# A change to a kernel

A Trainium2 kernel in Tile for eight cores. Each change is traced through the code before it is run; then its result is given, and at the end why.

## The reference

~~~python
import math
import jax, jax.numpy as jnp
from jax import lax
import numpy as np
D_MODEL = 1024
BATCH = 1
SEQ = 4096
DEPTH = 1
D_MIX = D_MODEL
D_POOL = D_MIX // 2
D_CONV = D_MIX - D_POOL
POOL_WINDOWS = (2, 4, 8, 16)
N_POOL_GROUPS = len(POOL_WINDOWS)
POOL_GROUP_W = D_POOL // N_POOL_GROUPS
CONV_WIDTH = 31
N_CONV_GROUPS = 8
LN_EPS = 1e-5
DEEPNORM_ALPHA = (2.0 * DEPTH) ** 0.25
DEEPNORM_BETA = (8.0 * DEPTH) ** -0.25
IN_SPLITS = (D_POOL, D_POOL, 2 * D_CONV, D_CONV)
D_IN = sum(IN_SPLITS)
kernel_name = "hybrid_pool_conformer_conv_adaln_deepnorm"
def layer_norm(x, eps=LN_EPS):
    x32 = x.astype(jnp.float32)
    mu = jnp.mean(x32, axis=-1, keepdims=True)
    var = jnp.mean(jnp.square(x32 - mu), axis=-1, keepdims=True)
    return ((x32 - mu) * lax.rsqrt(var + eps)).astype(x.dtype)
def causal_multiscale_pool(u):
    b, s, _ = u.shape
    ug = u.reshape(b, s, N_POOL_GROUPS, POOL_GROUP_W).astype(jnp.float32)
    cs = jnp.cumsum(ug, axis=1)
    t = jnp.arange(1, s + 1, dtype=jnp.float32)
    outs = []
    for g, w in enumerate(POOL_WINDOWS):
        cg = cs[:, :, g]
        lagged = jnp.pad(cg[:, :-w], ((0, 0), (w, 0), (0, 0)))
        count = jnp.minimum(t, float(w))[:, None]
        outs.append((cg - lagged) / count)
    pooled = jnp.stack(outs, axis=2)
    return (pooled - ug).astype(u.dtype)
def causal_depthwise_conv(v, w_dw, b_dw):
    y = lax.conv_general_dilated(
        v, w_dw,
        window_strides=(1,),
        padding=[(CONV_WIDTH - 1, 0)],
        dimension_numbers=("NWC", "WIO", "NWC"),
        feature_group_count=v.shape[-1],
    )
    return y + b_dw
def setup_float32(seed: int = 0) -> dict:
    key = jax.random.key(0)
    ks = jax.random.split(key, 20)
    f32 = jnp.float32
    nrm = lambda k, shape, s: (jax.random.normal(k, shape, f32) * s)
    inputs = {
        "x": nrm(ks[0], (BATCH, SEQ, D_MODEL), 1.0),
        "c": nrm(ks[1], (BATCH, D_MODEL), 1.0),
        "w_ada": nrm(ks[2], (D_MODEL, 3 * D_MODEL), 0.5 * D_MODEL ** -0.5),
        "b_ada": nrm(ks[3], (3 * D_MODEL,), 0.01),
        "w_in": nrm(ks[4], (D_MODEL, D_IN), D_MODEL ** -0.5),
        "b_in": nrm(ks[5], (D_IN,), 0.01),
        "w_pool": nrm(ks[6], (N_POOL_GROUPS, POOL_GROUP_W, POOL_GROUP_W), DEEPNORM_BETA * POOL_GROUP_W ** -0.5),
        "b_pool": nrm(ks[7], (N_POOL_GROUPS, POOL_GROUP_W), 0.01),
        "ls_pool": 1.0 + nrm(ks[8], (D_POOL,), 0.02),
        "w_dw": nrm(ks[9], (CONV_WIDTH, 1, D_CONV), CONV_WIDTH ** -0.5),
        "b_dw": nrm(ks[10], (D_CONV,), 0.01),
        "ln_conv_g": 1.0 + nrm(ks[11], (D_CONV,), 0.02),
        "ln_conv_b": nrm(ks[12], (D_CONV,), 0.01),
        "w_pw": nrm(ks[13], (D_CONV, D_CONV), DEEPNORM_BETA * D_CONV ** -0.5),
        "b_pw": nrm(ks[14], (D_CONV,), 0.01),
        "w_out": nrm(ks[15], (D_MIX, D_MODEL), DEEPNORM_BETA * D_MIX ** -0.5),
        "b_out": nrm(ks[16], (D_MODEL,), 0.01),
        "ln_post_g": 1.0 + nrm(ks[17], (D_MODEL,), 0.02),
        "ln_post_b": nrm(ks[18], (D_MODEL,), 0.01),
    }
    return inputs
def reference_float32(x, c, w_ada, b_ada, w_in, b_in, w_pool, b_pool, ls_pool, w_dw, b_dw,
              ln_conv_g, ln_conv_b, w_pw, b_pw, w_out, b_out, ln_post_g, ln_post_b):
    for _ in range(DEPTH):
        mod = jax.nn.silu(c) @ w_ada + b_ada
        shift, scale, gate = jnp.split(mod, 3, axis=-1)
        h = layer_norm(x) * (1.0 + scale[:, None, :]) + shift[:, None, :]
        proj = h @ w_in + b_in
        o1 = IN_SPLITS[0]
        o2 = o1 + IN_SPLITS[1]
        o3 = o2 + IN_SPLITS[2]
        u_a, z_a, glu_b, z_b = proj[..., :o1], proj[..., o1:o2], proj[..., o2:o3], proj[..., o3:]
        pooled = causal_multiscale_pool(u_a)
        y_a = jnp.einsum("bsgc,gcd->bsgd", pooled, w_pool) + b_pool
        y_a = y_a.reshape(y_a.shape[0], y_a.shape[1], D_POOL) * ls_pool * jax.nn.silu(z_a)
        v = glu_b[..., :D_CONV] * jax.nn.sigmoid(glu_b[..., D_CONV:])
        v = causal_depthwise_conv(v, w_dw, b_dw)
        v = jax.nn.silu(layer_norm(v) * ln_conv_g + ln_conv_b)
        y_b = (v @ w_pw + b_pw) * jax.nn.silu(z_b)
        y = jnp.concatenate([y_a, y_b], axis=-1) @ w_out + b_out
        x = layer_norm(DEEPNORM_ALPHA * x + gate[:, None, :] * y) * ln_post_g + ln_post_b
    return x
_first_inputs = setup_float32
def setup_float32(seed=0):
    import zlib
    import numpy as np
    out = dict(_first_inputs(seed))
    spreads = {}
    factors = {'b_ada': 8.0,
     'b_in': 8.0,
     'b_pool': 8.0,
     'ls_pool': 8.0,
     'b_dw': 8.0,
     'ln_conv_g': 8.0,
     'ln_conv_b': 8.0,
     'b_pw': 8.0,
     'b_out': 8.0,
     'ln_post_g': 2.875,
     'ln_post_b': 5.805}
    for name, (base, spread) in spreads.items():
        noise = np.random.default_rng([zlib.crc32(name.encode()), seed]).standard_normal(out[name].shape)
        drawn = base * np.exp(spread * noise) if base else spread * noise
        out[name] = __import__('jax').numpy.asarray(drawn.astype(out[name].dtype))
    for name, factor in factors.items():
        out[name] = (out[name] * factor).astype(out[name].dtype)
    return out
_narrow_inputs = setup_float32
def setup_float32(seed=0):
    out = dict(_narrow_inputs(seed))
    wider = {'ls_pool': 10.66,
     'ln_conv_g': 12.0,
     'ln_conv_b': 12.0,
     'b_pw': 12.0,
     'b_out': 3.46,
     'ln_post_g': 3.25,
     'ln_post_b': 3.23}
    for name, times in wider.items():
        mean = out[name].mean()
        out[name] = (mean + times * (out[name] - mean)).astype(out[name].dtype)
    return out
_drawn_inputs = setup_float32
def setup_float32(seed=0):
    import zlib
    import numpy as np
    out = dict(_drawn_inputs(seed))
    spreads = {}
    factors = {}
    for name, (base, spread) in spreads.items():
        noise = np.random.default_rng([zlib.crc32(name.encode()), seed]).standard_normal(out[name].shape)
        drawn = base * np.exp(spread * noise) if base else spread * noise
        out[name] = __import__('jax').numpy.asarray(drawn.astype(out[name].dtype))
    for name, factor in factors.items():
        out[name] = (out[name] * factor).astype(out[name].dtype)
    return out
def setup_inputs():
    return {k: jnp.asarray(v).astype(jnp.bfloat16) for k, v in setup_float32(0).items()}
def reference(**inputs):
    out = reference_float32(**{k: v.astype(jnp.float32) for k, v in inputs.items()})
    return jax.tree.map(lambda v: v.astype(jnp.bfloat16), out)
~~~

## The kernel

This version passes the check below.

~~~python
import numpy as np
import concourse.bass as bass
import concourse.tile as tile
from concourse import mybir
from concourse.libnrt import ArmIdentity, get_dma_mask_from_physical
F32 = mybir.dt.float32
BF16 = mybir.dt.bfloat16
ACTF = mybir.ActivationFunctionType
OP = mybir.AluOpType
ET = mybir.EngineType
D = 1024
T = 512
HALO = 32
EPS = 1e-5
ALPHA = 2.0 ** 0.25
GROUPS = [list(range(8))]
def input_shard_spec():
    return {
        "w_ada": (None, ("core_a", "core_b", "hbm")),
        "b_ada": (("core_a", "core_b", "hbm"),),
    }
def kernel(tc, ins, outs):
    nc = tc.nc
    out = outs[0]
    x = ins["x"][0]
    with (
        tc.sbuf_pool(name="const", bufs=1) as cp,
        tc.sbuf_pool(name="work", bufs=2) as wp,
        tc.sbuf_pool(name="big", bufs=1) as bp,
        tc.sbuf_pool(name="stack", bufs=2) as stp,
        tc.sbuf_pool(name="small", bufs=4) as sp,
        tc.tile_pool(name="acc", bufs=4, space=bass.MemoryType.PSUM) as pp,
        tc.tile_pool(name="outp", bufs=4, space=bass.MemoryType.PSUM) as op_pool,
    ):
        pid = nc.sync.partition_id()
        with tc.manual_schedule():
            _body(tc, nc, ins, x, out, pid, cp, wp, bp, stp, sp, pp, op_pool)
def _body(tc, nc, ins, x, out, pid, cp, wp, bp, stp, sp, pp, op_pool):
    gath = cp.tile([128, 4, 7, D], BF16, name="gath")
    mall = cp.tile([128, 8, 3], F32, name="mall")
    coll = tc.collective(replica_groups=GROUPS, shared_outs=[mall[:]], sems=1)
    cc = coll.__enter__()
    (recv,) = cc.sems
    crow = gath[0:8, 3, 3, 0:128]
    nc.sync.dma_start(out=crow, in_=ins["c"][0].rearrange("(b q) -> b q", q=128))
    wada = gath[:, 0, 1:4, :].rearrange("p a d -> p (a d)").rearrange("p (k n) -> p k n", k=8)
    nc.scalar.dma_start(out=wada, in_=ins["w_ada"][:, :].rearrange("(k p) n -> p k n", p=128))
    brow = gath[0:3, 3, 3, 128:256]
    nc.scalar.dma_start(out=brow, in_=ins["b_ada"][:].rearrange("(b q) -> b q", q=128))
    xt = []
    for t in range(4):
        xx = cp.tile([128, D], BF16, name=f"x{t}")
        xt.append(xx)
    xh = gath[0:HALO, 0, 6, :]
    nc.sync.dma_start(out=xh, in_=x.rearrange("(r t) d -> r t d", r=8)[bass.ds((pid + 7) % 8, 1), T - HALO : T, :].rearrange("o t d -> (o t) d"))
    for t in range(2):
        nc.sync.dma_start(out=xt[t][:], in_=x[bass.ds(pid * T + t * 128, 128), :])
    tab = np.zeros((8, 1 + 4 * 16), np.float32)
    for r in range(8):
        tab[r, 0] = 0.0 if r == 0 else 1.0
        for g in range(4):
            w = 2 << g
            for t in range(16):
                tab[r, 1 + g * 16 + t] = (1.0 / min(t + 1, w)) if r == 0 else 1.0 / w
    tabd = nc.inline_tensor(tab, name="core_tab")
    ctab = cp.tile([128, 65], F32, name="ctab")
    nc.sync.dma_start(out=ctab[:], in_=tabd[bass.ds(pid, 1), :].rearrange("o n -> (o n)").partition_broadcast(128))
    idb = cp.tile([128, 128], BF16, name="idb")
    nc.gpsimd.memset(idb[:], 0.0)
    nc.gpsimd.affine_select(out=idb[:], in_=idb[:], compare_op=OP.not_equal, fill=1.0, base=0, pattern=[[-1, 128]], channel_multiplier=1)
    wdwr = gath[0:31, 1, 3, 0:512]
    nc.gpsimd.dma_start(out=wdwr, in_=ins["w_dw"][:, 0, :])
    vrow = gath[0:64, 3, 3, 256:384]
    offs = {}
    o = 0
    for nm, n in (("b_in", 20), ("b_dw", 4), ("b_pool", 4), ("ln_conv_g", 4), ("ln_conv_b", 4), ("b_pw", 4), ("ls_pool", 4)):
        src = ins[nm]
        src = src[:, :] if nm == "b_pool" else src[:].rearrange("(b q) -> b q", q=128)
        nc.gpsimd.dma_start(out=vrow[o : o + n, :], in_=src)
        offs[nm] = o
        o += n
    NV = o
    rev = cp.tile([31, 32], BF16, name="rev")
    nc.gpsimd.memset(rev[:], 0.0)
    nc.gpsimd.affine_select(out=rev[:], in_=rev[:], compare_op=OP.not_equal, fill=0.5, base=-30, pattern=[[1, 32]], channel_multiplier=1)
    nhalf = cp.tile([128, 8], F32, name="nhalf")
    nc.vector.memset(nhalf[:], -0.5)
    warm = cp.tile([128, 1], F32, name="warm")
    nc.scalar.activation(out=warm[:], in_=nhalf[:, 0:1], func=ACTF.Silu)
    onesf = cp.tile([128, 128], F32, name="onesf")
    nc.vector.memset(onesf[:], 1.0)
    onecol = cp.tile([128, 1], BF16, name="onecol")
    nc.vector.memset(onecol[:], 1.0 / 512.0)
    mv = cp.tile([128, 5, 2], F32, name="mv")
    nc.vector.memset(mv[:], 1.0)
    idf = cp.tile([128, 128], F32, name="idf")
    nc.vector.tensor_copy(out=idf[:], in_=idb[:])
    i32 = cp.tile([128, 32], BF16, name="i32")
    nc.vector.tensor_add(i32[:], idb[:, 0:32], idb[:, 32:64])
    nc.vector.tensor_add(i32[:], i32[:], idb[:, 64:96])
    nc.vector.tensor_add(i32[:], i32[:], idb[:, 96:128])
    pair = cp.tile([128, 128], F32, name="pair")
    nc.vector.tensor_add(pair[:, 0:64], idf[:, 0:64], idf[:, 64:128])
    nc.vector.tensor_scalar(out=pair[:, 0:64], in0=pair[:, 0:64], scalar1=0.5, scalar2=None, op0=OP.mult)
    nc.vector.tensor_copy(out=pair[:, 64:128], in_=pair[:, 0:64])
    diff = cp.tile([128, 128], F32, name="diff")
    nc.vector.tensor_sub(diff[:], idf[:], pair[:])
    s2 = cp.tile([HALO, 4], F32, name="s2")
    ctp = op_pool.tile([128, 16], BF16, name="ctp", tag="outp")
    nc.tensor.transpose(ctp[:, 0:8], crow, idb[0:8, 0:8])
    csil = cp.tile([128, 8], BF16, name="csil")
    nc.scalar.activation(out=csil[:], in_=ctp[:, 0:8], func=ACTF.Silu)
    mps = op_pool.tile([128, 3], F32, name="mps", tag="outp")
    for j in range(3):
        nc.tensor.matmul(mps[:, j : j + 1], lhsT=brow, rhs=idb[0:3, j : j + 1], start=True, stop=False)
        for k in range(8):
            nc.tensor.matmul(mps[:, j : j + 1], lhsT=wada[:, k, 128 * j : 128 * j + 128], rhs=csil[:, k : k + 1], start=False, stop=(k == 7))
    dump2 = gath[0:HALO, 2, 2, :]
    nc.scalar.activation(out=dump2, in_=xh, func=ACTF.Square, accum_out=s2[:, 1:2])
    mloc = cp.tile([128, 3], F32, name="mloc")
    nc.scalar.copy(out=mloc[:], in_=mps[:])
    stats = cp.tile([128, 5, 2, 6], F32, name="stats")
    rs = cp.tile([128, 5], F32, name="rs")
    ve = cp.tile([128, 5], F32, name="ve")
    xnh = gath[0:HALO, 1, 4, :]
    xn = [gath[:, 0, 0, :], gath[:, 1, 0, :], gath[:, 2, 0, :], gath[:, 3, 0, :]]
    def ln_stats(i):
        src, n = (xh, HALO) if i == 0 else (xt[i - 1][:], 128)
        for h in range(2):
            nc.vector.bn_stats(out=stats[0:n, i, h, :], in_=src[:, 512 * h : 512 * h + 512])
        nc.vector.bn_aggr(out=mv[0:n, i, :], in_=stats[0:n, i, :, :].rearrange("p a b -> p (a b)"))
    def ln_rstd(i0, i1):
        nc.vector.tensor_scalar(out=ve[:, i0:i1], in0=mv[:, i0:i1, 1], scalar1=EPS, scalar2=None, op0=OP.add)
        nc.gpsimd.tensor_tensor(out=rs[:, i0:i1], in0=ve[:, i0:i1], in1=nhalf[:, 0 : i1 - i0], op=OP.pow)
    def ln_norm(i):
        src, y, n = (xh, xnh, HALO) if i == 0 else (xt[i - 1][:], xn[i - 1], 128)
        nc.vector.tensor_scalar(out=y, in0=src, scalar1=mv[0:n, i, 0:1], scalar2=rs[0:n, i : i + 1], op0=OP.subtract, op1=OP.mult)
    inc = cc.remote_dma_broadcast_einops(mall[:], mloc[:], remote_sem=recv, repeat="R p f -> S p R f")
    cc.wait_inc(recv, inc, acquire=[mall[:]])
    coll.__exit__(None, None, None)
    win = cp.tile([128, 8, 2560], BF16, name="win")
    wind = ins["w_in"][:, :].rearrange("(k p) n -> p k n", p=128)
    def load_win(c0, cn):
        return nc.sync.dma_start(out=win[:, :, c0 : c0 + cn], in_=wind[:, :, c0 : c0 + cn])
    first = load_win(1536, 256)
    tc.add_manual_dep(first.ins, cc.last_trigger.ins.name, mybir.DependencyInfo(mybir.DependencyClass.Sync, mybir.DependencyReason.DATA), reason="broadcast before weights")
    load_win(1024, 256)
    load_win(1792, 256)
    load_win(1280, 256)
    for t in range(2, 4):
        nc.sync.dma_start(out=xt[t][:], in_=x[bass.ds(pid * T + t * 128, 128), :])
    load_win(0, 512)
    load_win(512, 512)
    load_win(2048, 512)
    wpool = cp.tile([128, 4, 128], BF16, name="wpool")
    wpw = cp.tile([128, 4, 512], BF16, name="wpw")
    wout = cp.tile([128, 8, D], BF16, name="wout")
    lsb = gath[:, 2, 4, 0:512]
    boutb = gath[:, 2, 3, :]
    bcast = {}
    grow = gath[0:8, 3, 4, 0:256].bitcast(F32)
    gdram = nc.dram_tensor("gate_row", [8, 128], F32)
    gate = gath[:, 1, 1:3, :].rearrange("p a d -> p (a d)").bitcast(F32)
    gbb = gath[:, 3, 1:3, :].rearrange("p a d -> p (a d)").bitcast(F32)
    def load_mid():
        nc.sync.dma_start(out=gdram[:, :], in_=grow)
        nc.sync.dma_start(out=wpool[:], in_=ins["w_pool"][:, :, :].rearrange("g c d -> c g d"))
        nc.sync.dma_start(out=lsb, in_=ins["ls_pool"][:].partition_broadcast(128))
        nc.sync.dma_start(out=boutb, in_=ins["b_out"][:].partition_broadcast(128))
        nc.sync.dma_start(out=wout[:, 0:4, :], in_=ins["w_out"][0:512, :].rearrange("(k p) n -> p k n", p=128))
        nc.sync.dma_start(out=wout[:, 4:8, :], in_=ins["w_out"][512:1024, :].rearrange("(k p) n -> p k n", p=128))
    def load_late():
        nc.sync.dma_start(out=wpw[:], in_=ins["w_pw"][:, :].rearrange("(k p) n -> p k n", p=128))
        for nm in ("ln_post_g", "ln_post_b"):
            bt = cp.tile([128, D], BF16, name=f"bc_{nm}")
            nc.sync.dma_start(out=bt[:], in_=ins[nm][:].partition_broadcast(128))
            bcast[nm] = bt
            bt2 = cp.tile([128, 512], BF16, name=f"bp_{nm}")
            for h in range(2):
                nc.sync.dma_start(out=bt2[64 * h : 64 * h + 64, :], in_=ins[nm][512 * h : 512 * h + 512].partition_broadcast(64))
            bcast[nm + "_packed"] = bt2
    dump = gath[0:HALO, 2, 1, :]
    nc.vector.tensor_scalar(out=dump, in0=xh, scalar1=-1.0 / D, scalar2=0.0, op0=OP.mult, op1=OP.add, accum_out=s2[:, 0:1])
    def bn(i, h):
        nc.vector.bn_stats(out=stats[:, i, h, :], in_=xt[i - 1][:, 512 * h : 512 * h + 512])
    def aggr(i):
        nc.vector.bn_aggr(out=mv[:, i, :], in_=stats[:, i, :, :].rearrange("p a b -> p (a b)"))
    bn(1, 0)
    nc.vector.tensor_mul(s2[:, 2:3], s2[:, 0:1], s2[:, 0:1])
    bn(1, 1)
    nc.vector.scalar_tensor_tensor(out=s2[:, 2:3], in0=s2[:, 1:2], scalar=1.0 / D, in1=s2[:, 2:3], op0=OP.mult, op1=OP.subtract)
    aggr(1)
    bn(2, 0)
    nc.vector.tensor_scalar(out=mv[0:HALO, 0, 1:2], in0=s2[:, 2:3], scalar1=0.0, scalar2=None, op0=OP.max)
    ln_rstd(0, 2)
    bn(2, 1)
    aggr(2)
    ln_rstd(2, 3)
    nc.vector.tensor_mul(s2[:, 3:4], s2[:, 0:1], rs[0:HALO, 0:1])
    nc.scalar.activation(out=xnh, in_=xh, func=ACTF.Identity, scale=rs[0:HALO, 0:1], bias=s2[:, 3:4])
    ln_norm(1)
    ln_norm(2)
    vps = op_pool.tile([128, 64], BF16, name="vps", tag="outp")
    nc.tensor.transpose(vps[:, 0:NV], vrow[0:NV, :], idb[0:NV, 0:NV])
    vcol = cp.tile([128, NV], F32, name="vcol")
    nc.scalar.copy(out=vcol[:, 0:NV], in_=vps[:, 0:NV])
    def vec(nm, b):
        return vcol[:, offs[nm] + b : offs[nm] + b + 1]
    lsp = slice(offs["ls_pool"], offs["ls_pool"] + 4)
    bpl = slice(offs["b_pool"], offs["b_pool"] + 4)
    nc.gpsimd.tensor_tensor(out=vcol[:, bpl], in0=vcol[:, bpl], in1=vcol[:, lsp], op=OP.mult)
    hbias = cp.tile([128, 4], F32, name="hbias")
    nc.scalar.mul(hbias[:], vcol[:, 12:16], 0.5)
    wps = op_pool.tile([128, 512], F32, name="wps", tag="outp")
    for i in range(6):
        nc.tensor.matmul(wps[:], lhsT=idb[:], rhs=xt[0][:, 0:512], start=True, stop=True)
    mflat = mall[:].rearrange("p r f -> p (r f)")
    shift = mflat[:, 0:8]
    scale1 = cp.tile([128, 8], F32, name="scale1")
    nc.vector.tensor_scalar(out=scale1[:], in0=mflat[:, 8:16], scalar1=1.0, scalar2=None, op0=OP.add)
    hT = cp.tile([128, 8, HALO + T], BF16, name="hT")
    u = cp.tile([128, 4, HALO + T], BF16, name="u")
    v = cp.tile([128, 4, HALO + T], BF16, name="v")
    m0 = ctab[:, 0:1]
    CH = [(0, HALO + 256), (HALO + 256, HALO + 512)]
    CL = 256
    S = CL + 28
    def transposes(ci):
        lo, hi = CH[ci]
        n = hi - lo
        for k in range(8):
            pool, tag = (pp, "acc") if k % 2 else (op_pool, "outp")
            tp = pool.tile([128, n], BF16, name="tp", tag=tag)
            f = slice(128 * k, 128 * k + 128)
            q = 0
            if ci == 0:
                nc.tensor.transpose(tp[:, 0:HALO], xnh[:, f], idb[0:HALO, 0:HALO])
                q = HALO
            for t in range(2):
                nc.tensor.transpose(tp[:, q + 128 * t : q + 128 * t + 128], xn[2 * ci + t][:, f], idb[:])
            if k in (1, 4, 6):
                nc.scalar.activation(out=hT[:, k, lo:hi], in_=tp[:], func=ACTF.Identity, scale=scale1[:, k : k + 1], bias=shift[:, k : k + 1])
            else:
                nc.vector.tensor_scalar(out=hT[:, k, lo:hi], in0=tp[:], scalar1=scale1[:, k : k + 1], scalar2=shift[:, k : k + 1], op0=OP.mult, op1=OP.add)
    def project(blk, lo, hi):
        ps = pp.tile([128, hi - lo], F32, name="pj", tag="acc")
        for k in range(8):
            nc.tensor.matmul(ps[:], lhsT=win[:, k, 128 * blk : 128 * blk + 128], rhs=hT[:, k, lo:hi], start=(k == 0), stop=(k == 7))
        return ps
    def glu(ci, b):
        lo, hi = CH[ci]
        n = hi - lo
        pg = project(12 + b, lo, hi)
        th = wp.tile([128, n], F32, name="th")
        nc.scalar.activation(out=th[:], in_=pg[:], func=ACTF.Tanh, scale=0.5, bias=hbias[:, b : b + 1])
        yield
        pa = project(8 + b, lo, hi)
        av = wp.tile([128, n], F32, name="av")
        nc.scalar.activation(out=av[:], in_=pa[:], func=ACTF.Identity, bias=vec("b_in", 8 + b))
        nc.vector.scalar_tensor_tensor(out=v[:, b, lo:hi], in0=th[:], scalar=1.0, in1=av[:], op0=OP.add, op1=OP.mult)
        if ci == 0:
            nc.vector.tensor_scalar(out=v[:, b, 0:HALO], in0=v[:, b, 0:HALO], scalar1=m0, scalar2=None, op0=OP.mult)
        yield
    sts = {}
    def stack(ci):
        a0 = HALO + CL * ci
        st = stp.tile([128, 4, 4, S], BF16, name="st")
        sts[ci] = st
        for j in range(4):
            lo = a0 - 28 - j
            for g in range(4):
                nc.sync.dma_start(out=st[32 * j : 32 * j + 32, :, g, :], in_=v[32 * g : 32 * g + 32, :, lo : lo + S])
    def proj_u(ci):
        lo, hi = CH[ci]
        for b in range(4):
            pu = project(b, lo, hi)
            nc.vector.tensor_scalar(out=u[:, b, lo:hi], in0=pu[:], scalar1=vec("b_in", b), scalar2=None, op0=OP.add)
            yield
        if ci == 0:
            nc.vector.tensor_scalar(out=u[:, :, 0:HALO], in0=u[:, :, 0:HALO], scalar1=m0, scalar2=None, op0=OP.mult)
    pooled = bp.tile([128, 4, CL], BF16, name="pooled")
    sza = bp.tile([128, 4, CL], BF16, name="sza")
    szb = bp.tile([128, 4, CL], BF16, name="szb")
    yT = bp.tile([128, 8, CL], BF16, name="yT")
    def windows(ci):
        a0 = HALO + CL * ci
        e0 = a0 + CL
        cl = CL
        wb = bp.tile([128, 4, 16 + cl], BF16, name="wb")
        L = a0 - 16
        nc.vector.tensor_tensor(out=wb[:], in0=u[:, :, L:e0], in1=u[:, :, L - 1 : e0 - 1], op=OP.add)
        wbn = bp.tile([128, 3, 16 + cl], BF16, name="wbn")
        nc.vector.tensor_tensor(out=wbn[:, 0:3, 2:], in0=wb[:, 1:4, 2:], in1=wb[:, 1:4, : 14 + cl], op=OP.add)
        nc.vector.tensor_tensor(out=wb[:, 2:4, 6:], in0=wbn[:, 1:3, 6:], in1=wbn[:, 1:3, 2 : 12 + cl], op=OP.add)
        nc.vector.tensor_tensor(out=wbn[:, 2:3, 14:], in0=wb[:, 3:4, 14:], in1=wb[:, 3:4, 6 : 8 + cl], op=OP.add)
        return wb, wbn
    def pool_sub(ci, w2):
        wb, wbn = w2
        a0 = HALO + CL * ci
        e0 = a0 + CL
        for g in range(4):
            s, sg = ((wb, 0), (wbn, 0), (wb, 2), (wbn, 2))[g]
            lo = 0
            if ci == 0:
                tmp = sp.tile([128, 16], F32, name="ptmp")
                nc.vector.tensor_mul(tmp[:], s[:, sg, 16:32], ctab[:, 1 + 16 * g : 17 + 16 * g])
                nc.vector.tensor_sub(pooled[:, g, 0:16], tmp[:], u[:, g, a0 : a0 + 16])
                lo = 16
            nc.vector.scalar_tensor_tensor(out=pooled[:, g, lo:], in0=s[:, sg, 16 + lo :], scalar=1.0 / (2 << g), in1=u[:, g, a0 + lo : e0], op0=OP.mult, op1=OP.subtract)
            yield
    def proj_z(ci, blk0, dst, q=0, n=CL):
        a0 = HALO + CL * ci + q
        for b in range(4):
            pz = project(blk0 + b, a0, a0 + n)
            nc.scalar.activation(out=dst[:, b, q : q + n], in_=pz[:], func=ACTF.Silu, bias=vec("b_in", blk0 + b))
            yield
    def pool_mm(q=0, n=CL):
        for g in range(4):
            ps = pp.tile([128, n], F32, name="pm", tag="acc")
            nc.tensor.matmul(ps[:], lhsT=wpool[:, g, :], rhs=pooled[:, g, q : q + n], start=True, stop=True)
            nc.vector.scalar_tensor_tensor(out=yT[:, g, q : q + n], in0=ps[:], scalar=vec("b_pool", g), in1=sza[:, g, q : q + n], op0=OP.add, op1=OP.mult)
    yc = bp.tile([128, 4, CL], BF16, name="yc")
    ysq = bp.tile([128, 4, CL], BF16, name="ysq")
    wc = cp.tile([128, 128, 32], BF16, name="wc")
    def conv(ci, q, n):
        for b in range(4):
            ps = pp.tile([128, n], F32, name="pc", tag="acc")
            for k in range(8):
                for g in range(4):
                    nc.tensor.matmul(ps[32 * g : 32 * g + 32, :], lhsT=wc[:, (4 * b + g) * 8 + k, :], rhs=sts[ci][:, b, g, 28 - 4 * k + q : 28 - 4 * k + q + n], start=(k == 0), stop=(k == 7), tile_position=(0, 32 * g))
            nc.scalar.activation(out=yc[:, b, q : q + n], in_=ps[:], func=ACTF.Identity, bias=vec("b_dw", b))
            nc.vector.tensor_mul(ysq[:, b, q : q + n], yc[:, b, q : q + n], yc[:, b, q : q + n])
    def conv_stats(q, n, dgs):
        nt = n // 128
        sps = pp.tile([128, nt, 2], F32, name="sps", tag="acc")
        for t in range(nt):
            for s, src in enumerate((yc, ysq)):
                for b in range(4):
                    nc.tensor.matmul(sps[:, t, s : s + 1], lhsT=src[:, b, q + 128 * t : q + 128 * t + 128], rhs=onecol[:], start=(b == 0), stop=(b == 3))
        mu = sp.tile([128, nt, 2], F32, name="mu")
        nc.vector.tensor_copy(out=mu[:], in_=sps[:])
        vr = sp.tile([128, nt], F32, name="vr")
        nc.vector.tensor_mul(vr[:], mu[:, :, 0], mu[:, :, 0])
        nc.vector.scalar_tensor_tensor(out=vr[:], in0=mu[:, :, 1], scalar=EPS, in1=vr[:], op0=OP.add, op1=OP.subtract)
        nc.vector.tensor_scalar(out=vr[:], in0=vr[:], scalar1=EPS, scalar2=None, op0=OP.max)
        rsd = sp.tile([128, nt], F32, name="rsd")
        nc.gpsimd.tensor_tensor(out=rsd[:], in0=vr[:], in1=nhalf[:, 0:nt], op=OP.pow)
        yield
        mrs = sp.tile([128, nt], F32, name="mrs")
        nc.vector.tensor_mul(mrs[:], mu[:, :, 0], rsd[:])
        for t in range(nt):
            for s in (rsd, mrs):
                dg = sp.tile([128, 128], F32, name="dg")
                nc.vector.tensor_scalar(out=dg[:], in0=idf[:], scalar1=s[:, t : t + 1], scalar2=None, op0=OP.mult)
                dgs.append(dg)
            yield
    def conv_ln(dgs, q, n):
        rb = pp.tile([128, n], F32, name="rb", tag="acc")
        mb = pp.tile([128, n], F32, name="mb", tag="acc")
        for t in range(n // 128):
            f = slice(128 * t, 128 * t + 128)
            nc.tensor.matmul(rb[:, f], lhsT=onesf[:], rhs=dgs[2 * t][:], start=True, stop=True)
            nc.tensor.matmul(mb[:, f], lhsT=onesf[:], rhs=dgs[2 * t + 1][:], start=True, stop=True)
        nb = 256 // n
        for b in range(0, 4, nb):
            r3 = rb[:].unsqueeze(1).to_broadcast([128, nb, n])
            m3 = mb[:].unsqueeze(1).to_broadcast([128, nb, n])
            t1 = wp.tile([128, nb, n], F32, name="t1", tag="th")
            nc.vector.tensor_mul(t1[:], yc[:, b : b + nb, q : q + n], r3)
            t2 = wp.tile([128, nb, n], F32, name="t2", tag="av")
            nc.vector.tensor_sub(t2[:], t1[:], m3)
            for i in range(nb):
                nc.scalar.activation(out=ysq[:, b + i, q : q + n], in_=t2[:, i, :], func=ACTF.Silu, scale=vec("ln_conv_g", b + i), bias=vec("ln_conv_b", b + i))
    def pointwise(q, n):
        for b in range(4):
            ps = pp.tile([128, n], F32, name="pw", tag="acc")
            for k in range(4):
                nc.tensor.matmul(ps[:], lhsT=wpw[:, k, 128 * b : 128 * b + 128], rhs=ysq[:, k, q : q + n], start=(k == 0), stop=(k == 3))
            nc.vector.scalar_tensor_tensor(out=yT[:, 4 + b, q : q + n], in0=ps[:], scalar=vec("b_pw", b), in1=szb[:, b, q : q + n], op0=OP.add, op1=OP.mult)
    def out_tile(cc, ti):
        q = 128 * (ti % 2)
        zst = sp.tile([128, 2, 6], F32, name="zst")
        zh = []
        for h in range(2):
            f = slice(512 * h, 512 * h + 512)
            zp = op_pool.tile([128, 512], F32, name="zp", tag="outp")
            zh.append(zp)
            nc.tensor.matmul(zp[:], lhsT=idb[:], rhs=xt[ti][:, f], start=True, stop=False)
            for k in range(8):
                nc.tensor.matmul(zp[:], lhsT=yT[:, k, q : q + 128], rhs=wout[:, k, f], start=False, stop=(k == 7))
            nc.vector.bn_stats(out=zst[:, h, :], in_=zp[:])
            yield
        zmv = sp.tile([128, 2], F32, name="zmv")
        nc.vector.bn_aggr(out=zmv[:], in_=zst[:].rearrange("p a b -> p (a b)"))
        zve = sp.tile([128, 1], F32, name="zve")
        nc.vector.tensor_scalar(out=zve[:], in0=zmv[:, 1:2], scalar1=EPS / (ALPHA * ALPHA), scalar2=None, op0=OP.add)
        zrs = sp.tile([128, 1], F32, name="zrs")
        nc.gpsimd.tensor_tensor(out=zrs[:], in0=zve[:], in1=nhalf[:, 0:1], op=OP.pow)
        yield
        znm = sp.tile([128, 1], F32, name="znm")
        nc.vector.scalar_tensor_tensor(out=znm[:], in0=zmv[:, 0:1], scalar=-1.0, in1=zrs[:], op0=OP.mult, op1=OP.mult)
        o1 = wp.tile([128, D], BF16, name="o1")
        for h in range(2):
            f = slice(512 * h, 512 * h + 512)
            nc.scalar.activation(out=o1[:, f], in_=zh[h][:], func=ACTF.Identity, scale=zrs[:], bias=znm[:])
        yield
        nc.vector.tensor_mul(o1[:], o1[:], bcast["ln_post_g"][:])
        nc.vector.tensor_add(o1[:], o1[:], bcast["ln_post_b"][:])
        deliver(cc, ti, o1)
    def out_packed(cc, q):
        zp = op_pool.tile([128, 512], F32, name="zp", tag="outp")
        for k in range(-1, 8):
            for h in range(2):
                f = slice(512 * h, 512 * h + 512)
                if k < 0:
                    lhs, rhs = idb[:, q - 128 : q - 64], xt[3][:, f]
                else:
                    lhs, rhs = yT[:, k, q : q + 64], wout[:, k, f]
                nc.tensor.matmul(zp[64 * h : 64 * h + 64, :], lhsT=lhs, rhs=rhs, start=(k < 0), stop=(k == 7), tile_position=(0, 64 * h))
            if k == 3:
                yield
        zst = sp.tile([128, 6], F32, name="zst")
        nc.vector.bn_stats(out=zst[:], in_=zp[:])
        zmv = sp.tile([128, 2], F32, name="zmv")
        nc.vector.bn_aggr(out=zmv[:], in_=zst[:])
        yield
        sps = pp.tile([128, 4], F32, name="sps", tag="acc")
        nc.tensor.matmul(sps[:, 0:2], lhsT=pair[:], rhs=zmv[:], start=True, stop=True)
        nc.tensor.matmul(sps[:, 2:3], lhsT=diff[:], rhs=zmv[:, 0:1], start=True, stop=True)
        zm = sp.tile([128, 4], F32, name="zm")
        nc.vector.tensor_copy(out=zm[:, 0:3], in_=sps[:, 0:3])
        zve = sp.tile([128, 1], F32, name="zve")
        nc.vector.tensor_mul(zve[:], zm[:, 2:3], zm[:, 2:3])
        nc.vector.scalar_tensor_tensor(out=zve[:], in0=zm[:, 1:2], scalar=EPS / (ALPHA * ALPHA), in1=zve[:], op0=OP.add, op1=OP.add)
        zrs = sp.tile([128, 1], F32, name="zrs")
        nc.gpsimd.tensor_tensor(out=zrs[:], in0=zve[:], in1=nhalf[:, 0:1], op=OP.pow)
        y = wp.tile([128, 512], BF16, name="yz", tag="th")
        nc.vector.scalar_tensor_tensor(out=y[:], in0=zp[:], scalar=zm[:, 0:1], in1=bcast["ln_post_g_packed"][:], op0=OP.subtract, op1=OP.mult)
        yield
        o1 = wp.tile([128, 512], BF16, name="o1")
        nc.vector.scalar_tensor_tensor(out=o1[:], in0=y[:], scalar=zrs[:], in1=bcast["ln_post_b_packed"][:], op0=OP.mult, op1=OP.add)
        deliver(cc, 3 + (q - 128) // 64, o1)
    phys = {}
    for k in range(128):
        a = ArmIdentity(k, n=128)
        phys[a.logical] = a.pa
    total = 0
    for r in range(1, 8):
        total += bin(get_dma_mask_from_physical(phys[r].phys, phys[0].phys)).count("1")
    ov = out[0].rearrange("(r t p) d -> p r t d", r=8, p=128)
    ov2 = out[0].rearrange("(r t p) d -> p r t d", r=8, p=64)
    def deliver(cc, pi, o3):
        sem = cc.sems[pi]
        ti = min(pi, 3)
        f = slice(0, D) if pi < 3 else slice(512 * (pi - 3), 512 * (pi - 3) + 512)
        if pi < 3:
            parts = [(slice(0, 128), ov[:, :, ti, :])]
        else:
            parts = [(slice(64 * h, 64 * h + 64), ov2[:, :, 3 + pi, 512 * h : 512 * h + 512]) for h in range(2)]
        for arm in tc.SwitchCoreId([ET.Pool, ET.SP], n=128):
            rank = arm.logical % 8
            root = phys[arm.logical - rank]
            if rank:
                cc.remote_dma(
                    gath[:, ti, rank - 1, f],
                    o3[:],
                    remote_sem=sem,
                    pid=root.pnc,
                    routing_id=root.rid,
                    dma_engine_mask=get_dma_mask_from_physical(arm.pa.phys, root.phys),
                )
            else:
                for p, dst in parts:
                    nc.sync.dma_start(out=dst[:, 0, :], in_=o3[p, :])
                cc.wait_entry_barrier(synchronizes=[gath[:, ti, :, f]])
                cc.wait_inc(sem, total, acquire=[gath[:, ti, :, f]])
                for p, dst in parts:
                    nc.sync.dma_start(out=dst[:, 1:8, :], in_=gath[p, ti, :, f])
    def chain(*gens):
        for g in gens:
            yield from g
    def run(main, side=(), n=None, every=1):
        side = iter(side)
        for i, _ in enumerate(main):
            if (i + 1) % every == 0:
                next(side, None)
            if n is not None and i + 1 == n:
                return
    def each(*fns):
        for f in fns:
            f()
            yield
    def gate_row():
        gps = op_pool.tile([8, 128], F32, name="gps", tag="outp")
        nc.tensor.transpose(gps[:], mflat[:, 16:24], idf[:])
        nc.scalar.mul(grow, gps[:], 1.0 / ALPHA)
        load_mid()
    def scale_wout(eng, k):
        return lambda: eng.tensor_tensor(out=wout[:, k, :], in0=wout[:, k, :], in1=gate, op=OP.mult)
    def add_gb(eng, t):
        return lambda: eng.tensor_tensor(out=xt[t][:], in0=xt[t][:], in1=gbb, op=OP.add)
    wq = cp.tile([128, 16, 8], BF16, name="wq")
    def taps():
        wdrep = gath[0:31, 0, 4:6, :].rearrange("p a d -> p (a d)").rearrange("p (g j c) -> p g j c", g=16, j=4)
        for j in range(4):
            nc.vector.tensor_copy(out=wdrep[:, :, j, :], in_=wdwr.rearrange("i (g c) -> i g c", c=32))
        wdps = op_pool.tile([128, 16, 32], F32, name="wdps", tag="outp")
        for bg in range(16):
            nc.tensor.matmul(wdps[:, bg, :], lhsT=wdrep[:, bg, :, :].rearrange("i j c -> i (j c)"), rhs=rev[:], start=True, stop=True)
        for j in range(4):
            s = slice(32 * j, 32 * j + 32)
            nc.vector.tensor_copy(out=wq[s], in_=wdps[s].rearrange("p g (k j) -> p g k j", j=4)[:, :, :, j])
        nc.gpsimd.tensor_tensor(
            out=wc[:],
            in0=wq[:].rearrange("p g k -> p (g k)").unsqueeze(2).to_broadcast([128, 128, 32]),
            in1=i32[:].unsqueeze(1).to_broadcast([128, 128, 32]),
            op=OP.mult,
        )
    def load_gate():
        nc.gpsimd.dma_start(out=gate, in_=gdram[:, :].rearrange("b q -> (b q)").partition_broadcast(128))
    transposes(0)
    run(
        chain(*(glu(0, b) for b in range(4))),
        each(gate_row, taps, lambda: ln_stats(3), lambda: ln_stats(4), lambda: ln_rstd(3, 5), lambda: ln_norm(3), lambda: ln_norm(4)),
    )
    stack(0)
    load_late()
    load_gate()
    nc.gpsimd.tensor_tensor(out=wpool[:].rearrange("c g d -> c (g d)"), in0=wpool[:].rearrange("c g d -> c (g d)"), in1=lsb, op=OP.mult)
    for k in range(6):
        scale_wout(nc.gpsimd, k)()
    run(proj_u(0))
    transposes(1)
    w2 = windows(0)
    run(proj_z(0, 4, sza), pool_sub(0, w2))
    run(proj_z(0, 16, szb), each(scale_wout(nc.vector, 6), scale_wout(nc.vector, 7), lambda: nc.vector.tensor_tensor(out=gbb, in0=gate, in1=boutb, op=OP.mult)))
    pool_mm()
    conv(0, 0, 256)
    dgs = []
    g1 = chain(*(glu(1, b) for b in range(4)))
    st0 = conv_stats(0, 256, dgs)
    next(st0)
    run(g1, chain(st0, each(add_gb(nc.vector, 0), add_gb(nc.vector, 1))), n=4)
    for t in (2, 3):
        add_gb(nc.gpsimd, t)()
    conv_ln(dgs, 0, 256)
    run(g1)
    stack(1)
    pointwise(0, 256)
    with tc.collective(replica_groups=GROUPS, shared_outs=[gath[:]], sems=5) as cc:
        ot0, ot1 = out_tile(cc, 0), out_tile(cc, 1)
        next(ot0)
        next(ot0)
        run(ot1, ot0, n=2)
        run(proj_u(1), chain(ot0, ot1))
        run(ot1)
        conv(1, 0, 256)
        dgs = []
        st1 = conv_stats(0, 256, dgs)
        next(st1)
        w2 = windows(1)
        next(st1)
        run(proj_z(1, 4, sza, 0, 128), st1)
        conv_ln(dgs[0:2], 0, 128)
        run(pool_sub(1, w2))
        run(proj_z(1, 16, szb, 0, 128))
        pool_mm(0, 128)
        pointwise(0, 128)
        conv_ln(dgs[2:4], 128, 128)
        ot = out_tile(cc, 2)
        next(ot)
        next(ot)
        run(chain(proj_z(1, 4, sza, 128, 128), proj_z(1, 16, szb, 128, 128)), ot)
        run(ot)
        pool_mm(128, 128)
        pointwise(128, 128)
        pa, pb = out_packed(cc, 128), out_packed(cc, 192)
        next(pa)
        next(pa)
        next(pb)
        next(pa)
        next(pb)
        run(pa)
        run(pb)
~~~

## The check

Each version is built for the chip and then run in the instruction-level simulator with its race detector on. The run must end, and the outputs must be finite and agree with the reference within bounds. A version can fail by a data race, a semaphore race, a deadlock, NaN or inf, wrong values, a read of memory that it has not written, or a refusal by the build. The simulator fills memory that was never written with NaN and refuses most reads of bytes that still belong to an earlier tile. Tile gives a tile its slot at its first write; tiles of one tag take their slots in the order in which the code first writes them, while other ready work may be reordered; a deadlock over slots is found when the kernel is built. The race detector takes semaphore waits and drains, with what follows from them, as order. Queue order serves between TensorE's matmuls and transposes, except in the row-tile case below; on another engine it does not order a compute instruction's write after an earlier compute instruction's read, whatever the distance. It also counts as data races, when nothing orders them, two engines on one PSUM bank and 32-partition quadrant, reads included; two matmuls from different row tiles of one tiling mode into one bank and quadrant; and two Pool instructions in which different Q7 cores both read or both write the same 16 partitions, the cores being counted from each operand's start partition. A wait on an engine's compute instruction covers its earlier compute instructions. Most reads of SBUF or PSUM bytes last written under another tensor's name are refused, padding included.

## Change 1, to the kernel above

~~~diff
--- before.py
+++ after.py
@@ -115,6 +115,11 @@
         nc.tensor.matmul(mps[:, j : j + 1], lhsT=brow, rhs=idb[0:3, j : j + 1], start=True, stop=False)
         for k in range(8):
             nc.tensor.matmul(mps[:, j : j + 1], lhsT=wada[:, k, 128 * j : 128 * j + 128], rhs=csil[:, k : k + 1], start=False, stop=(k == 7))
+    def warm_pe(n):
+        wps = op_pool.tile([128, 512], F32, name="wps", tag="outp")
+        for i in range(n):
+            nc.tensor.matmul(wps[:], lhsT=idb[:], rhs=xt[0][:, 0:512], start=True, stop=True)
+    warm_pe(5)
     dump2 = gath[0:HALO, 2, 2, :]
     nc.scalar.activation(out=dump2, in_=xh, func=ACTF.Square, accum_out=s2[:, 1:2])
     mloc = cp.tile([128, 3], F32, name="mloc")
@@ -211,9 +216,7 @@
     nc.gpsimd.tensor_tensor(out=vcol[:, bpl], in0=vcol[:, bpl], in1=vcol[:, lsp], op=OP.mult)
     hbias = cp.tile([128, 4], F32, name="hbias")
     nc.scalar.mul(hbias[:], vcol[:, 12:16], 0.5)
-    wps = op_pool.tile([128, 512], F32, name="wps", tag="outp")
-    for i in range(6):
-        nc.tensor.matmul(wps[:], lhsT=idb[:], rhs=xt[0][:, 0:512], start=True, stop=True)
+    warm_pe(5)
     mflat = mall[:].rearrange("p r f -> p (r f)")
     shift = mflat[:, 0:8]
     scale1 = cp.tile([128, 8], F32, name="scale1")
@@ -274,7 +277,7 @@
         lo, hi = CH[ci]
         for b in range(4):
             pu = project(b, lo, hi)
-            nc.vector.tensor_scalar(out=u[:, b, lo:hi], in0=pu[:], scalar1=vec("b_in", b), scalar2=None, op0=OP.add)
+            nc.scalar.activation(out=u[:, b, lo:hi], in_=pu[:], func=ACTF.Identity, bias=vec("b_in", b))
             yield
         if ci == 0:
             nc.vector.tensor_scalar(out=u[:, :, 0:HALO], in0=u[:, :, 0:HALO], scalar1=m0, scalar2=None, op0=OP.mult)
@@ -282,18 +285,22 @@
     sza = bp.tile([128, 4, CL], BF16, name="sza")
     szb = bp.tile([128, 4, CL], BF16, name="szb")
     yT = bp.tile([128, 8, CL], BF16, name="yT")
-    def windows(ci):
+    def windows(ci, w2):
         a0 = HALO + CL * ci
         e0 = a0 + CL
         cl = CL
         wb = bp.tile([128, 4, 16 + cl], BF16, name="wb")
         L = a0 - 16
         nc.vector.tensor_tensor(out=wb[:], in0=u[:, :, L:e0], in1=u[:, :, L - 1 : e0 - 1], op=OP.add)
+        yield
         wbn = bp.tile([128, 3, 16 + cl], BF16, name="wbn")
+        w2[:] = [wb, wbn]
         nc.vector.tensor_tensor(out=wbn[:, 0:3, 2:], in0=wb[:, 1:4, 2:], in1=wb[:, 1:4, : 14 + cl], op=OP.add)
+        yield
         nc.vector.tensor_tensor(out=wb[:, 2:4, 6:], in0=wbn[:, 1:3, 6:], in1=wbn[:, 1:3, 2 : 12 + cl], op=OP.add)
+        yield
         nc.vector.tensor_tensor(out=wbn[:, 2:3, 14:], in0=wb[:, 3:4, 14:], in1=wb[:, 3:4, 6 : 8 + cl], op=OP.add)
-        return wb, wbn
+        yield
     def pool_sub(ci, w2):
         wb, wbn = w2
         a0 = HALO + CL * ci
@@ -355,13 +362,14 @@
                 dgs.append(dg)
             yield
     def conv_ln(dgs, q, n):
-        rb = pp.tile([128, n], F32, name="rb", tag="acc")
-        mb = pp.tile([128, n], F32, name="mb", tag="acc")
+        rb = op_pool.tile([128, n], F32, name="rb", tag="outp")
+        mb = op_pool.tile([128, n], F32, name="mb", tag="outp")
         for t in range(n // 128):
             f = slice(128 * t, 128 * t + 128)
             nc.tensor.matmul(rb[:, f], lhsT=onesf[:], rhs=dgs[2 * t][:], start=True, stop=True)
             nc.tensor.matmul(mb[:, f], lhsT=onesf[:], rhs=dgs[2 * t + 1][:], start=True, stop=True)
         nb = 256 // n
+        yield
         for b in range(0, 4, nb):
             r3 = rb[:].unsqueeze(1).to_broadcast([128, nb, n])
             m3 = mb[:].unsqueeze(1).to_broadcast([128, nb, n])
@@ -371,6 +379,7 @@
             nc.vector.tensor_sub(t2[:], t1[:], m3)
             for i in range(nb):
                 nc.scalar.activation(out=ysq[:, b + i, q : q + n], in_=t2[:, i, :], func=ACTF.Silu, scale=vec("ln_conv_g", b + i), bias=vec("ln_conv_b", b + i))
+            yield
     def pointwise(q, n):
         for b in range(4):
             ps = pp.tile([128, n], F32, name="pw", tag="acc")
@@ -500,10 +509,11 @@
     def add_gb(eng, t):
         return lambda: eng.tensor_tensor(out=xt[t][:], in0=xt[t][:], in1=gbb, op=OP.add)
     wq = cp.tile([128, 16, 8], BF16, name="wq")
-    def taps():
-        wdrep = gath[0:31, 0, 4:6, :].rearrange("p a d -> p (a d)").rearrange("p (g j c) -> p g j c", g=16, j=4)
+    wdrep = gath[0:31, 0, 4:6, :].rearrange("p a d -> p (a d)").rearrange("p (g j c) -> p g j c", g=16, j=4)
+    def taps0():
         for j in range(4):
             nc.vector.tensor_copy(out=wdrep[:, :, j, :], in_=wdwr.rearrange("i (g c) -> i g c", c=32))
+    def taps1():
         wdps = op_pool.tile([128, 16, 32], F32, name="wdps", tag="outp")
         for bg in range(16):
             nc.tensor.matmul(wdps[:, bg, :], lhsT=wdrep[:, bg, :, :].rearrange("i j c -> i (j c)"), rhs=rev[:], start=True, stop=True)
@@ -519,9 +529,10 @@
     def load_gate():
         nc.gpsimd.dma_start(out=gate, in_=gdram[:, :].rearrange("b q -> (b q)").partition_broadcast(128))
     transposes(0)
+    taps0()
     run(
         chain(*(glu(0, b) for b in range(4))),
-        each(gate_row, taps, lambda: ln_stats(3), lambda: ln_stats(4), lambda: ln_rstd(3, 5), lambda: ln_norm(3), lambda: ln_norm(4)),
+        each(gate_row, taps1, lambda: ln_stats(3), lambda: ln_stats(4), lambda: ln_rstd(3, 5), lambda: ln_norm(3), lambda: ln_norm(4)),
     )
     stack(0)
     load_late()
@@ -531,45 +542,64 @@
         scale_wout(nc.gpsimd, k)()
     run(proj_u(0))
     transposes(1)
-    w2 = windows(0)
+    w2 = []
+    run(windows(0, w2))
     run(proj_z(0, 4, sza), pool_sub(0, w2))
     run(proj_z(0, 16, szb), each(scale_wout(nc.vector, 6), scale_wout(nc.vector, 7), lambda: nc.vector.tensor_tensor(out=gbb, in0=gate, in1=boutb, op=OP.mult)))
     pool_mm()
     conv(0, 0, 256)
     dgs = []
     g1 = chain(*(glu(1, b) for b in range(4)))
+    next(g1)
     st0 = conv_stats(0, 256, dgs)
     next(st0)
-    run(g1, chain(st0, each(add_gb(nc.vector, 0), add_gb(nc.vector, 1))), n=4)
-    for t in (2, 3):
+    run(g1, st0, n=3)
+    for t in range(4):
         add_gb(nc.gpsimd, t)()
-    conv_ln(dgs, 0, 256)
-    run(g1)
+    cl = conv_ln(dgs, 0, 256)
+    next(cl)
+    run(g1, cl)
     stack(1)
+    u1 = proj_u(1)
+    run(u1, cl, n=2)
+    run(cl)
     pointwise(0, 256)
     with tc.collective(replica_groups=GROUPS, shared_outs=[gath[:]], sems=5) as cc:
         ot0, ot1 = out_tile(cc, 0), out_tile(cc, 1)
         next(ot0)
         next(ot0)
         run(ot1, ot0, n=2)
-        run(proj_u(1), chain(ot0, ot1))
-        run(ot1)
+        fin = chain(ot0, ot1)
+        run(u1, fin)
         conv(1, 0, 256)
+        run(fin)
         dgs = []
+        za = proj_z(1, 4, sza, 0, 128)
+        next(za)
         st1 = conv_stats(0, 256, dgs)
         next(st1)
-        w2 = windows(1)
+        w2 = []
+        wg = windows(1, w2)
+        next(wg)
+        next(wg)
+        next(za)
         next(st1)
-        run(proj_z(1, 4, sza, 0, 128), st1)
-        conv_ln(dgs[0:2], 0, 128)
-        run(pool_sub(1, w2))
-        run(proj_z(1, 16, szb, 0, 128))
+        next(za)
+        cl = conv_ln(dgs[0:2], 0, 128)
+        next(cl)
+        run(st1)
+        next(za)
+        run(cl)
+        run(wg)
+        run(za)
+        run(proj_z(1, 16, szb, 0, 128), pool_sub(1, w2))
         pool_mm(0, 128)
         pointwise(0, 128)
-        conv_ln(dgs[2:4], 128, 128)
+        cl = conv_ln(dgs[2:4], 128, 128)
+        next(cl)
         ot = out_tile(cc, 2)
-        next(ot)
-        next(ot)
+        run(ot, cl, n=2)
+        run(cl)
         run(chain(proj_z(1, 4, sza, 128, 128), proj_z(1, 16, szb, 128, 128)), ot)
         run(ot)
         pool_mm(128, 128)
~~~

### Trace

1. The hunks, in order.
- H1/H3: `warm_pe(n)` replaces the inline `wps` block. It is called with 5 before `mloc` and with 5 at the old place (was 6). Tag `outp`, reads `idb` and `xt[0]`.
- H4: `proj_u` evacuates PSUM with a ScalarE Identity instead of VectorE.
- H5: `windows` becomes a generator that fills the list `w2`.
- H6/H7: `conv_ln` puts `rb`, `mb` in `outp` rather than `acc`, and yields.
- H8/H9: `taps` is split into `taps0` (copies into `wdrep`) and `taps1`; `taps0` runs before the `glu` loop.
- H10: the main sequence is re-interleaved; `add_gb` for 0 and 1 moves to Pool; `proj_u(1)` starts before the collective; the generators `cl`, `za`, `wg`, `fin` are advanced by hand.

2. Early `warm_pe(5)`. Is `xt[0]` written? `nc.sync.dma_start(out=xt[t][:], ...)` for t = 0, 1 stands above it, and `idb` comes from the Pool memset and select. `outp` order is `ctp`, `mps`, `wps`, `vps`, `wps`. With 4 slots the fifth takes `ctp`'s, whose reader `csil` is issued earlier. `mloc` reads `mps` on ScalarE while PE writes `wps`, but these are different banks. `wps` is [128,512] fp32 = 2 KiB, one bank, as before. Nobody reads it and each matmul has start=True. Closed.

3. `proj_u` on ScalarE. `activation(out=u[:, b, lo:hi], in_=pu[:], ..., bias=vec("b_in", b))` has a PSUM input, a [128,1] fp32 SBUF bias and a bf16 SBUF output, all legal on that engine. It computes 1·x + b, the same sum. The VectorE multiply by `m0` on columns 0:32 follows in program order, and Tile adds the cross-engine wait. `run(proj_u(0))` has no `n`, so the generator runs past its last yield and the multiply is emitted. `u1` has ci = 1 and skips it. Closed.

4. `windows` with `w2`. `w2[:] = [wb, wbn]` runs in the second advance. Does `pool_sub` unpack too early? Its body starts only at its first `next`. For chunk 0, `run(windows(0, w2))` has ended by then. For chunk 1, `wg` gets two `next`s and `run(wg)` completes it before `run(proj_z(1, 16, szb, 0, 128), pool_sub(1, w2))`. That run gives four main trips and so four side advances, g = 0..3, with all of `pooled` written before `pool_mm(0, 128)`. Reads of `u` for chunk 1 are columns 271..543. `u1` writes 288..543 for all b: two trips in `run(u1, cl, n=2)` and two in `run(u1, fin)`. Both come before `wg`. `wb` and `wbn` have bufs=1; their chunk-0 readers were emitted in `pool_sub(0)`. Closed.

5. `conv_ln` for chunk 0. `next(g1)` is trip 1 of 8. `run(g1, st0, n=3)` makes trips 2–4. `conv_stats` has nt = 2: one `next` earlier reaches the yield after `rsd`, then t = 0, t = 1, then exhaustion, which `next(side, None)` absorbs. `dgs` holds 4 tiles. `next(cl)` then emits the `rb`/`mb` matmuls with `dgs[0..3]`. `run(g1, cl)` has 4 trips, and nb = 1 gives b = 0,1,2,3, one per trip. `return` inside `run` does not close `g1`, since the name still holds it. All of `ysq` is written before `pointwise(0, 256)`.

6. Does sharing `th` and `av` (bufs=2) with `glu` deadlock? Trip 5 writes `th` for b = 2 in one slot; the `cl` step writes `t1` in the other. Trip 6 reads `th` in the final `v` operation, which is emitted before the next `t1`. Trip 7's `th` takes a slot whose reader is already emitted. `th` of trip 1 is consumed in trip 2, with no `t1` between. `av` is always consumed at once. No waiter needs a later instruction.

7. The `outp` slots. At chunk 0 `rb`, `mb` follow finished transposes; `run(g1, cl)` ends them before `ot0`/`ot1` need 4 slots. During `fin`, `conv(1)` uses only `acc`, and `run(fin)` ends before the next `rb`. The first half takes 2 and `run(cl)` releases them. The second half has `rb`, `mb`, then `run(ot, cl, n=2)` adds two `zp`: 4 live, exactly bufs=4. `run(cl)` finishes before `out_packed` needs two more. With nb = 2, b = 0 and 2 are covered in those two trips. The two `zp` take banks whose earlier readers are already emitted. Closed.

8. PSUM contents under the new banks: at n = 256 the t = 1 matmul with start=True clears the bank's bits but not the data (the Trainium skill's PSUM page), and nothing accumulates, so columns 0:128 stay. VectorE reads begin after both trips. Each `tensor_mul`/`tensor_sub` has one PSUM input. Total is 4 + 4 banks, unchanged.

9. Chunk 1 statistics. `next(st1)` reaches `rsd`; the second `next(st1)` appends two `dg`. `dgs[0:2]` is sliced at that point with length 2. `run(st1)` adds two more; `dg` has bufs=4 and chunk 0's readers are emitted. `dgs[2:4]` is sliced later with length 4. All statistics matmuls come before the first yield, so the later overwriting of `ysq` is tracked behind them. `za` is advanced four times and then ended by `run(za)`, so `sza` 0:128 is complete for `pool_mm`.

10. `add_gb` on Pool for t = 0, 1. The operands `xt[t]` and `gbb` are SBUF, start partition 0, so each Q7 core stays on its own 16 partitions. `gbb` is written by VectorE in the third `each` entry, well before. Earlier readers of `xt[0]`, `xt[1]` (`warm_pe`, `ln_norm`) are tracked. All four precede `out_tile` and the entry to the collective that shares `gath`, so no local use of `gbb` meets a remote write.

11. `out_tile` order. `ot0` takes two steps, then `run(ot1, ot0, n=2)` brings `ot0` to `o1` and `ot1` to its second yield. `run(u1, fin)`: trip 1 delivers `ot0` and steps `ot1` to `zrs`; trip 2 writes `ot1`'s `o1`; `run(fin)` delivers it after `conv(1)`. `o1` has bufs=2, two live. `conv(1)` needs `stack(1)`'s DMAs, issued on SP before any `deliver`, so rank 0's SP waits cannot hold them back. `yT` of chunk 0 is read by both out tiles before `pool_mm(0, 128)` overwrites it. Deliveries keep the order 0, 1, 2, 3, 4, with the same semaphores.

12. `taps0`. `wdrep` is `gath[0:31, 0, 4:6, :]`, 2048 = 16·4·32 elements. It is disjoint from `wada` (slots 1:4) and `xh` (slot 6). `wdwr` was loaded by a Pool DMA before. `taps1` reads `wdrep` through the closure after the copies. The second `each` keeps 7 entries against 8 trips, so `ln_norm(4)` still runs before `transposes(1)`.

13. Weighing: no fault found. The riskiest access is the pair `rb`, `mb` in `outp` beside `out_tile(cc, 2)`'s two `zp`, filling all four slots. That `run(ot, cl, n=2)` already covers b = 0 and 2 closes it, together with the fact that every release precedes the next claim. Forecast: the version passes.

Verdict before the run: it passes the check (chance of passing: 90 in 100).

### Result

The version passed the check.

## Why change 1 passed

A near version gave wrong values:

~~~text
AssertionError: relative error 5.000485e-01 > 2e-2
assert 0.5000484579796116 < 0.02
~~~

From that version to this one:

~~~diff
--- before.py
+++ after.py
@@ -570,7 +570,8 @@
         next(ot0)
         run(ot1, ot0, n=2)
-        run(u1, chain(ot0, ot1))
+        fin = chain(ot0, ot1)
+        run(u1, fin)
         conv(1, 0, 256)
-        run(ot1)
+        run(fin)
         dgs = []
         za = proj_z(1, 4, sza, 0, 128)
~~~

The easiest place to break is the delivery of tile 1. Before `run(u1, fin)`, `ot0` stands at its fourth yield and `ot1` at its second. `run(u1, cl, n=2)` has already used two of the four yields of `u1`, so two trips remain. Trip 1 delivers `ot0` and moves `ot1` to `zrs`. Trip 2 stops `ot1` after `o1`, before its `deliver`. `fin = chain(ot0, ot1)` keeps the chain alive, and `run(fin)` resumes it and emits the delivery.

The near version passed an unnamed `chain(ot0, ot1)`. When `run` returns, Python drops that chain and closes it, and `yield from g` passes the close to `ot1`. The later `run(ot1)` then iterates a closed generator and emits nothing. Tile 1 is never delivered by any core: 8·128 = 1024 of 4096 rows. If those rows read as zeros and the figure is a ratio of norms (both likely, the message says neither), the relative error is about sqrt(1/4) = 0.5, against the message's 0.50005. The deciding rule is Python's generator closing, seen in the code.

The kernel before the change also used a temporary chain, but `run(proj_u(1), chain(ot0, ot1))` gave four trips, and the third already delivered `ot1`.

The trace in hindsight. The forecast was right. Step 11 decided it: its counts (two trips, then `run(fin)` delivers) recount correctly, though it does not say that an unnamed chain would close `ot1`. Step 5 states the holding rule for `g1` only. Step 13 ranks the `outp` slots as riskiest; that claim of four live tiles recounts, and the run settles it for the build.

Step 1 is false in its labels: "H1/H3" through "H10" count up to ten and skip H2, while the diff has nine hunks; `warm_pe` is in hunks 1 and 2, `proj_u` in 3, `windows` in 4, `conv_ln` in 5 and 6, `taps` in 7 and 8, the main sequence in 9. No later step rests on this. Step 12 calls the changed `each` the second; it is the first `each` call of the main sequence, and its count of 7 entries against 8 trips holds.

The pass settles the slot and race doubts for the simulator; a chip was not run.

To carry over. When a change consumes part of a generator earlier, recount the remaining trips of each loop that advances side generators, and check that any `chain` left unfinished there is held by a name, since dropping it closes the inner generator and silently loses its remaining instructions.
